# A change to a kernel

A Trainium2 kernel in raw Bass. Each change is traced through the code before it is run; then its result is given, and at the end why.

## The inputs

From the reference program:

~~~python
D_MODEL = 1024
BATCH = 1
SEQ = 1024
DEPTH = 1
CHUNK = 64
D_MLSTM = D_MODEL // 2
D_POOL = D_MODEL - D_MLSTM
N_HEADS = 4
HEAD_DIM = D_MLSTM // N_HEADS
CONV_WIDTH = 4
POOL_WINDOWS = (2, 4, 8, 16)
N_POOL_GROUPS = len(POOL_WINDOWS)
POOL_GROUP_DIM = D_POOL // N_POOL_GROUPS
N_EXPERT_GROUPS = 4
EXPERTS_PER_GROUP = 8
N_EXPERTS = N_EXPERT_GROUPS * EXPERTS_PER_GROUP
TOP_K = 2
D_EXPERT = D_MODEL // 2
MOE_BLOCK = 128
EPS = 1e-6
COL_U = 0
COL_V = COL_U + D_MLSTM
COL_O = COL_V + D_MLSTM
COL_I = COL_O + D_MLSTM
COL_F = COL_I + N_HEADS
COL_P = COL_F + N_HEADS
IN_COLS = COL_P + D_POOL
N_MIXERS = 3
N_HEADS_2 = 16
HEAD_DIM_2 = D_MODEL // N_HEADS_2
Q_BLOCK = 128
SG_CHUNK = 128
SG_WIDTH = D_MODEL
SG_GROUPS = 8
SG_GROUP_DIM = SG_WIDTH // SG_GROUPS
CONV_WIDTH_2 = 31
D_FF = 4 * D_MODEL
N_A = (DEPTH + 2) // N_MIXERS
N_B = (DEPTH + 1) // N_MIXERS
N_C = DEPTH // N_MIXERS
_drawn_inputs = setup_inputs
def setup_inputs(seed=0):
    out = dict(first_inputs(seed))
    for name, value in second_inputs(seed + 1).items():
        if name != "x":
            out[name + "_2"] = value
    return out
def setup_inputs(seed=0):
    import zlib
    import numpy as np
    out = dict(_drawn_inputs(seed))
    spreads = {}
    factors = {'b_igate': 200.0,
     'mlstm_norm_g': 3.845,
     'b_pool': 3.77,
     'b_router_group': 4.393,
     'b_router_expert': 4.141,
     'final_g': 2.733,
     'norm_mix_2': 7.982,
     'fox_q_norm_2': 8.0,
     'fox_k_norm_2': 8.0,
     'norm_mlp_2': 8.0}
    for name, (base, spread) in spreads.items():
        noise = np.random.default_rng([zlib.crc32(name.encode()), seed]).standard_normal(out[name].shape)
        drawn = base * np.exp(spread * noise) if base else spread * noise
        out[name] = jnp.asarray(drawn.astype(out[name].dtype))
    for name, factor in factors.items():
        out[name] = (out[name] * factor).astype(out[name].dtype)
    return out
~~~

## The kernel

This version passes the check below. Parts that the changes do not touch are left out, as marked.

~~~python
from contextlib import ExitStack
import concourse.bass as bass
from concourse import mybir
F32 = mybir.dt.float32
F32R = mybir.dt.float32r
I32 = mybir.dt.int32
U32 = mybir.dt.uint32
BF16 = mybir.dt.bfloat16
ALU = mybir.AluOpType
ACT = mybir.ActivationFunctionType
X = mybir.AxisListType.X
P = 128
S = 1024
D = 1024
TT = S // P
KT = D // P
HALF = 512
EPS = 1e-6
SHIFT_A, SCALE_A, GATE_A, SHIFT_F, SCALE_F, GATE_F = range(6)
# ... lines 20 to 30 left out
MINB = S * 2 // P
MAXB = S * 2 // P + NE
HF = 16
DH = 64
PAIRS = HF // 2
FF = 4096
FB = FF // HALF
def build(nc, a, out):
    top = ExitStack()
    with top:
        def sbuf(ctx, name, shape, dt=F32):
            return ctx.enter_context(nc.sbuf_tensor(name, shape, dt))
        sems = []
        def phase(f, *more, free=True):
            def sem(name):
                sems.append(nc.alloc_semaphore(name))
                return sems[-1]
            f(nc, a, sbuf, sem, psum, bank, ident, ones, mhalf, mods, *more)
            if free:
                nc.clear_and_free_semaphores(sems)
                nc.all_engine_barrier()
                sems.clear()
        psum = top.enter_context(nc.psum_tensor("psum", [P, 8, HALF], F32))
        bank = [psum[:, i, :] for i in range(8)]
        ident = sbuf(top, "ident", [P, P])
        ones = sbuf(top, "ones", [P, P])
        mhalf = sbuf(top, "minus_half", [P, 1])
        mods = nc.dram_tensor("modulation_rows", [12, D], F32, kind="Internal").ap()
        normed_dram = nc.dram_tensor("normed_rows", [S, D], F32, kind="Internal").ap()
        moe_dram = nc.dram_tensor("expert_rows", [MAXB * P, D], F32, kind="Internal").ap()
        f_dram = nc.dram_tensor("log_forget_sums", [HF, S], F32, kind="Internal").ap()
        heads_dram = nc.dram_tensor("heads_outputs", [D, S], F32, kind="Internal").ap()
        rows_dram = (nc.dram_tensor("decay_rows", [TT, HM * P], F32, kind="Internal").ap(),
                     nc.dram_tensor("inter_rows", [TT, HM * P], F32, kind="Internal").ap(),
                     nc.dram_tensor("state_decays", [1, TT * HM], F32, kind="Internal").ap())
        x1_dram = nc.dram_tensor("first_residual", [S, D], F32, kind="Internal").ap()
        x2_dram = nc.dram_tensor("second_residual", [S, D], F32, kind="Internal").ap()
        with ExitStack() as xs:
            chosen = (sbuf(xs, "group_logits", [P, TT, 8]), sbuf(xs, "group_max", [P, TT, 8]), sbuf(xs, "expert_max", [P, TT, 8]),
                      sbuf(xs, "expert_onehot", [P, 2, TT, NE], BF16), sbuf(xs, "membership", [P, TT, NE], BF16), sbuf(xs, "iota_32", [P, NE]))
            phase(mixer, x1_dram, normed_dram, moe_dram, rows_dram, chosen)
            phase(moe, x1_dram, normed_dram, moe_dram, x2_dram, chosen)
# ... lines 73 to 82 stand in the diff
    DM = HM * P
    decay_dram, inter_dram, aprev_dram = rows_dram
    gl8, gm8, em8, oh, mem, io = chosen
    with ExitStack() as ctx:
        ucT = sbuf(ctx, "ucT", [P, HM, S])
        sgo = sbuf(ctx, "sigmoid_oT", [P, HM, S])
        vaug = sbuf(ctx, "v_aug", [P, TT, HM, P + 1])
        yT = sbuf(ctx, "yT", [P, 2 * HM, S])
        pcol = sbuf(ctx, "param_cols", [P, 40])
        zrow = sbuf(ctx, "gate_rows", [P, 2, S])
        bif = sbuf(ctx, "gate_bias", [HM, 2])
        hTh = sbuf(ctx, "mix_hT_high", [P, KT, S], F32R)
        hTl = sbuf(ctx, "mix_hT_low", [P, KT, S], F32R)
# ... lines 96 to 100 left out
        sq = sbuf(ctx, "x_square", [P, D])
        stat = sbuf(ctx, "x_stat", [P, TT, 2])
# ... lines 103 to 127 left out
        hrow, gain, shift = ucT[:, 0:2, :], ucT[:, 2, :], ucT[:, 3, :]
        spare = vaug[:].rearrange("p t h e -> p (t h e)")[:, 0:4 * D].rearrange("p (r n) -> p r n", r=4)
        mrow = sq[0:1, :]
        wl = [sem("x_w0"), sem("x_w1")]
        s_hi, s_lo, mm, ev, cv, pc, z, s_vt, s_vc, s_sl = [sem("x_" + n) for n in
            ("w_high", "w_low", "proj", "evac", "conv", "pcol", "const", "v_turned", "v_copied", "silu")]
        s_c, s_cs, s_f0, s_b0, s_gr, s_gain, s_shift = [sem("m_" + n) for n in
            ("c_loaded", "c_silu", "first_acc", "first_sums", "gain_row", "gain", "shift")]
# ... lines 136 to 139 left out
        s_x = [sem(f"y_x{n}") for n in range(4)]
        s_sq, s_e, s_rs, s_sc, s_h, s_tr, s_hh, s_hl = [sem("y_" + n) for n in
            ("square", "eps", "rstd", "scaled", "h", "turned", "h_high", "h_low")]
# ... lines 143 to 148 left out
        r_z, r_abs, r_ln, r_ch, r_exp, r_st, r_tr, r_pk = [sem("g_" + n) for n in
            ("mask", "abs", "log", "chain", "exp", "stored", "turned", "columns")]
        s_fix, p_ch, p_sum, p_mm, p_ev = [sem("p_" + n) for n in ("fix", "chain", "summed", "product", "evac")]
# ... lines 152 to 158 left out
        woh, wol = hTh, hTl
        wo_ks = [4, 5, 6, 7, 0, 1, 2, 3]
        hTt = wb[:, 0]
        wo_raw = [acc[:, 0, :], acc[:, 1, :], bt[:, 0, :], bt[:, 1, :], sq[:], hTt.rearrange("p k t -> p (k t)"), acc[:, 0, :], acc[:, 1, :]]
        grow = wb[:, 1].rearrange("p k t -> p (k t)")
        yh, yl = wbh[:, 0], wbh[:, 1]
        gain2, shift2 = grow, zrow[:, 1, :]
        zeros = wbl[:, 0].rearrange("p k t -> p (k t)").bitcast(F32)
        scale2 = hTt.rearrange("p k t -> p (k t)")
        xt, xn = acc, bt
        state = sq[:, 0:HM * (P + 1)].rearrange("p (h e) -> p h e", e=P + 1)
# ... lines 170 to 173 left out
        o_wh, o_wl, o_yh, o_yl, o_ph, o_pl, o_pool, o_mm = [sem("o_" + n) for n in
            ("w_high", "w_low", "y_high", "y_low", "pool_high", "pool_low", "pool_used", "mm")]
# ... lines 176 to 179 left out
        n_x1, n_sq, n_e, n_rs, n_sc, n_xn, n_tr, n_ht, n_lg, n_lc, n_gain, n_ch = [sem("norm_" + n) for n in
# ... lines 181 to 183 left out
        NT = len(tiles)
        first = {kind: [t[0] for t in tiles].index(kind) for kind in "ugpvo"}
# ... lines 186 to 194 left out
        def turned(t):
            b = 4 + 2 * (t % 2)
            return psum[:, b:b + 2, :].rearrange("p b (k t) -> p (b k) t", t=P)
# ... lines 198 to 202 left out
        with nc.Block() as block:
            @block.sync
            def _(sp):
# ... lines 206 to 209 left out
                def x_tile(t):
# ... lines 211 to 213 left out
                    sp.dma_start(xr[:, t % 4, :], a["x"][0, t * P:(t + 1) * P, :]).then_inc(s_x[t % 4], 16)
                def weights(n):
                    kind, m, at = tiles[n]
                    if n >= 2:
                        sp.wait_ge(s_lo, n - 1)
                    if kind == "g":
                        for g in range(2):
                            sp.dma_start(wb[:, n % 2, :, 32 * g:32 * g + HM], w_in_pk[:, :, at + HM * g:at + HM * (g + 1)]).then_inc(wl[n % 2], 16)
                    else:
                        sp.dma_start(wb[:, n % 2], w_in_pk[:, :, at:at + P]).then_inc(wl[n % 2], 16)
# ... lines 224 to 249 left out
                sp.dma_start(spare[:, 3, :], a["norm1_g"].to_broadcast([P, D])).then_inc(s_gr, 16)
# ... lines 251 to 276 left out
                def rows(c):
                    if c >= 1:
                        sp.wait_ge(c_dl, 2 * c - 1)
                    sp.dma_start(negm, decay_dram[c:c + 1, :].to_broadcast([P, DM])).then_inc(d_neg, 16)
                    if c >= 1:
                        if c >= 2:
                            sp.wait_ge(c_qs, c - 1)
                        sp.dma_start(inter, inter_dram[c:c + 1, :].to_broadcast([P, DM])).then_inc(d_int, 16)
                def x_again(c):
                    if c >= 2:
                        sp.wait_ge(d_x1[c % 2], 16 * (c // 2))
                        sp.wait_ge(n_sc, c - 1)
# ... lines 289 to 292 left out
                sp.dma_start(aprb[:], aprev_dram.to_broadcast([P, TT * HM])).then_inc(d_apr, 16)
                sp.wait_ge(s_lo, NT - 1)
                sp.dma_start(grow, mods[GATE_A:GATE_A + 1, :].to_broadcast([P, D])).then_inc(d_gate, 16)
# ... lines 296 to 300 left out
                sp.dma_start(shift2, mods[SHIFT_F:SHIFT_F + 1, :].to_broadcast([P, D])).then_inc(d_rows, 16)
                sp.wait_ge(s_lo, NT)
# ... lines 303 to 308 left out
                sp.dma_start(scale2, mods[SCALE_F:SCALE_F + 1, :].to_broadcast([P, D])).then_inc(d_rows, 16)
                sp.wait_ge(o_wg, 8)
                sp.dma_start(gain2, a["norm2_g"].to_broadcast([P, D])).then_inc(d_rows, 16)
                sp.wait_ge(o_wl, 8)
                x_again(0)
                for i in range(1, TT + 2):
# ... lines 315 to 319 left out
                    if i >= 2:
                        sp.wait_ge(n_xn, i - 1)
                        sp.dma_start(normed_dram[(i - 2) * P:(i - 1) * P, :], xn[:, i % 2, :]).then_inc(d_xn[i % 2], 16)
# ... lines 323 to 329 left out
            def _(pool):
# ... lines 331 to 358 left out
                for g in range(HM):
                    win = 2 << g
                    pool.wait_ge(ev, place[first["p"] + g, 1])
                    src = pp[:, g, :]
                    for j in range(g + 1):
# ... lines 364 to 367 left out
                        src = dst
# ... lines 369 to 429 left out
            def _(act):
# ... lines 431 to 436 left out
                def square(t):
                    act.wait_ge(s_x[t % 4], 16 * (t // 4 + 1))
                    if t >= 1:
                        act.wait_ge(s_sq, t)
                    act.activation(sq[:], xr[:, t % 4, :], ACT.Square, accum_out=stat[:, t, 0:1]).then_inc(s_sq, 1)
# ... lines 442 to 444 left out
                def high(n):
# ... lines 446 to 451 left out
                def evac(n, hf):
                    kind, m, _ = tiles[n]
# ... lines 454 to 460 left out
                    src = bank[2 * (n % 2) + hf]
# ... lines 462 to 556 left out
                for i in range(TT + 2):
# ... lines 558 to 597 left out
                    if i < TT:
# ... lines 599 to 601 left out
                        for h in range(HM):
                            ins = act.activation(hn[:, h * P:(h + 1) * P], num[:, h // 2, h % 2, 0:P], ACT.Square, scale=cst[:, 1, h:h + 1],
                                                 accum_out=cst[:, 2, h:h + 1])
# ... lines 605 to 613 left out
            def _(dve):
                def scaled(t):
# ... lines 616 to 637 left out
                def low(n):
                    dve.wait_ge(s_hi, n + 1)
                    dve.tensor_tensor(wbl[:, n % 2], wb[:, n % 2], wbh[:, n % 2].bitcast(F32), ALU.subtract).then_inc(s_lo, 1)
                def convolve(m):
                    dve.wait_ge(ev, place[m, 1])
                    for j in range(CW):
                        src = uT[:, m, 0:S - j]
# ... lines 645 to 861 left out
                def product(n, hf):
                    at = slice(hf * HALF, (hf + 1) * HALF)
                    for k in range(KT):
                        ins = split_mm(pe, bank[2 * (n % 2) + hf], (wbh[:, n % 2, k, :], wbl[:, n % 2, k, :]), (hTh[:, k, at], hTl[:, k, at]),
                                       k == 0, k == KT - 1)
                    ins.then_inc(mm, 1)
# ... lines 868 to 1036 left out
def moe(nc, a, sbuf, sem, psum, bank, ident, ones, mhalf, mods, x1_dram, normed_dram, moe_dram, x2_out, chosen):
    gl8, gm8, em8, oh, mem, io = chosen
    with ExitStack() as ctx:
# ... lines 1040 to 1045 left out
        stat = sbuf(ctx, "moe_stat", [P, TT, 2])
        WE = KT * DE
        raw = {m: sbuf(ctx, "w_" + m, [P, WE]) for m in ("gate", "up", "down")}
        ld = {m: sem("b_load_" + m) for m in raw}
# ... lines 1050 to 1113 left out
            def over_blocks(eng, body):
                before_last = eng.value_load(npair[0:1, 0:1], min_val=MINB // 2 - 1, max_val=MAXB // 2 - 1)
                with eng.Fori(0, before_last) as i:
                    for u in range(2):
                        body(i * 2 + u, u, 2 if u else 3)
                for u in range(2):
                    body(before_last * 2 + u, u, 1 - u)
                return before_last + 1
# ... lines 1122 to 1399 left out
        with ExitStack() as c2:
# ... lines 1401 to 1407 left out
            s_fg, s_a, s_b, s_m, s_y, s_sq, s_e, s_rs, s_o = [sem("e_" + n) for n in ("gain", "first", "second", "gated", "residual", "square", "eps", "rstd", "out")]
            s_g = [[sem(f"e_gather{k}{u}") for u in range(4)] for k in range(2)]
            s_st = [sem("e_store0"), sem("e_store1")]
            with nc.Block() as block:
                @block.sync
                def _(sp):
                    sp.dma_start(fg[:], a["final_g"].rearrange("(o n) -> o n", o=1).to_broadcast([P, D])).then_inc(s_fg, 16)
                    sp.dma_start(grow[:], mods[GATE_F:GATE_F + 1, :].to_broadcast([P, D])).then_inc(s_fg, 16)
                    for t in range(TT):
                        sp.wait_ge(s_o, t + 1)
                        sp.dma_start(x2_out[t * P:(t + 1) * P, :], xo[:, t % 2, :]).then_inc(s_st[t % 2], 16)
                    for u in range(2):
                        sp.wait_ge(s_st[u], 16 * (TT // 2))
                @block.gpsimd
                def _(pool):
# ... lines 1423 to 1439 left out
                def _(act):
                    def square(t):
                        act.wait_ge(s_y, t + 1)
                        if t >= 1:
                            act.wait_ge(s_sq, t)
                        act.activation(sq[:], x1[:, t, :], ACT.Square, accum_out=stat[:, t, 0:1]).then_inc(s_sq, 1)
                    for t in range(TT):
                        act.wait_ge(s_g[0][t % 4], 16 * (t // 4 + 1))
                        if t >= 2:
                            act.wait_ge(s_y, t - 1)
                        act.activation(yy[:, t % 2, :], r0[:, t % 4, :], ACT.Copy, scale=gate2[:, t, 0:1]).then_inc(s_a, 1)
                        if t >= 1:
                            square(t - 1)
                    square(TT - 1)
                @block.vector
                def _(dve):
# ... lines 1456 to 1474 left out
def split_mm(pe, out, stationary, moving, start, stop):
    (sh, sl), (mh, ml) = stationary, moving
    pe.matmul(out, sh, mh, start=start, stop=False)
    pe.matmul(out, sh, ml, start=False, stop=False)
    return pe.matmul(out, sl, mh, start=False, stop=stop)
def norm_turn(nc, ctx, tag, sbuf, sem, psum, ident, mhalf, gain_row, mods, scale_at, shift_at, hTh, hTl, src, src_dram, ahead=None):
    stat = sbuf(ctx, tag + "_stat", [P, TT, 2])
    sq = sbuf(ctx, tag + "_sq", [P, D])
    xn = sbuf(ctx, tag + "_xn", [P, 2, D])
    gain = sbuf(ctx, tag + "_gain", [P, D])
    scale = sbuf(ctx, tag + "_scale", [P, D])
    shift = sbuf(ctx, tag + "_shift", [P, D])
    s_ld = [sem(tag + "_load0"), sem(tag + "_load1")]
    s_sq, s_e, s_rs, s_sc, s_xn, s_tr, s_hi, s_lo, s_rows, s_gain = [sem(tag + "_" + n) for n in
        ("square", "eps", "rstd", "scaled", "normed", "turned", "high", "low", "mod_rows", "gain")]
    ring = src.shape[1]
    def turned(t):
        return psum[:, 2 * (t % 2):2 * (t % 2) + 2, :].rearrange("p b (k t) -> p (b k) t", t=P)
    with nc.Block() as block:
        @block.sync
        def _(sp):
            sp.dma_start(gain[:], gain_row.to_broadcast([P, D])).then_inc(s_rows, 16)
            sp.dma_start(scale[:], mods[scale_at:scale_at + 1, :].to_broadcast([P, D])).then_inc(s_rows, 16)
            sp.dma_start(shift[:], mods[shift_at:shift_at + 1, :].to_broadcast([P, D])).then_inc(s_rows, 16)
            if ahead:
                ahead(sp)
            if src_dram is not None:
                for t in range(TT):
                    if t >= ring:
                        sp.wait_ge(s_sc, t - ring + 1)
                        sp.wait_ge(s_sq, t - ring + 1)
                    sp.dma_start(src[:, t % ring, :], src_dram[t * P:(t + 1) * P, :]).then_inc(s_ld[t % 2], 16)
        @block.scalar
        def _(act):
            def high(t):
                act.wait_ge(s_tr, t + 1)
                act.activation(hTh[:, :, t * P:(t + 1) * P], turned(t), ACT.Copy).then_inc(s_hi, 1)
            for t in range(TT):
                if src_dram is not None:
                    act.wait_ge(s_ld[t % 2], 16 * (t // 2 + 1))
                if t >= 1:
                    act.wait_ge(s_sq, t)
                act.activation(sq[:], src[:, t % ring, :], ACT.Square, accum_out=stat[:, t, 0:1]).then_inc(s_sq, 1)
                if t >= 2:
                    high(t - 2)
            high(TT - 2)
            high(TT - 1)
        @block.gpsimd
        def _(pool):
            for t in range(TT):
                pool.wait_ge(s_sq, t + 1)
                pool.tensor_scalar(stat[:, t, 0:1], stat[:, t, 0:1], 1.0 / D, EPS, ALU.mult, ALU.add).then_inc(s_e, 1)
                pool.wait_ge(s_e, t + 1)
                pool.tensor_tensor(stat[:, t, 1:2], stat[:, t, 0:1], mhalf[:], ALU.pow).then_inc(s_rs, 1)
        @block.vector
        def _(dve):
# ... lines 1531 to 1537 left out
            def low(t):
# ... lines 1539 to 1549 left out
        def _(pe):
            for t in range(TT):
                pe.wait_ge(s_xn, t + 1)
                if t >= 2:
                    pe.wait_ge(s_lo, t - 1)
                for k in range(KT):
                    ins = pe.transpose(turned(t)[:, k, :], xn[:, t % 2, k:D:KT], ident[:])
                ins.then_inc(s_tr, 1)
def attention(nc, a, sbuf, sem, psum, bank, ident, ones, mhalf, mods, x2_dram, f_dram, o_dram):
    w_pk = a["fox_w_in_2"][0].rearrange("(p k) n -> p k n", k=KT)
    with ExitStack() as outer:
        hTh = sbuf(outer, "fox_hT_high", [P, KT, S], F32R)
        hTl = sbuf(outer, "fox_hT_low", [P, KT, S], F32R)
# ... lines 1563 to 1565 left out
        with ExitStack() as c2:
# ... lines 1567 to 1572 left out
            with nc.Block() as block:
                @block.sync
                def _(sp):
                    sp.wait_ge(s_z, 1)
                    sp.dma_start(wf[:, :, 0:HF], w_pk[:, :, 3 * D:3 * D + HF]).then_inc(s_wf, 16)
                    sp.dma_start(fb[:], a["fox_b_f_2"][0].rearrange("(h o) -> h o", o=1)).then_inc(s_wf, 16)
                    sp.wait_ge(s_ch, 7)
                    sp.dma_start(f_dram, fr[:, 1, :]).then_inc(s_st, 16)
                    sp.wait_ge(s_st, 16)
                @block.gpsimd
                def _(pool):
                    pool.memset(wf[:], 0.0).then_inc(s_z, 1)
                @block.tensor
                def _(pe):
                    pe.wait_ge(s_wl, 1)
                    for hf in range(2):
                        at = slice(hf * HALF, (hf + 1) * HALF)
                        for k in range(KT):
                            ins = split_mm(pe, bank[4 + hf], (wfh[:, k, :], wfl[:, k, :]), (hTh[:, k, at], hTl[:, k, at]), k == 0, k == KT - 1)
                        ins.then_inc(s_f, 1)
                @block.scalar
                def _(act):
                    act.wait_ge(s_wf, 32)
                    act.activation(wfh[:], wf[:], ACT.Copy).then_inc(s_wh, 1)
                    act.wait_ge(s_ch, 3)
                    act.activation(fr[:, 1, :], fr[:, 1, :], ACT.Exp, scale=-1.0).then_inc(s_ch, 1)
                    act.wait_ge(s_ch, 4)
                    act.activation(fr[:, 1, :], fr[:, 1, :], ACT.Ln, bias=1.0).then_inc(s_ch, 1)
                @block.vector
                def _(dve):
                    dve.wait_ge(s_wh, 1)
                    dve.tensor_tensor(wfl[:], wf[:], wfh[:].bitcast(F32), ALU.subtract).then_inc(s_wl, 1)
                    for hf in range(2):
                        dve.wait_ge(s_f, hf + 1)
                        dve.tensor_scalar(fr[:, 0, hf * HALF:(hf + 1) * HALF], bank[4 + hf][0:HF, :], fb[:], None, ALU.add).then_inc(s_ch, 1)
                    dve.wait_ge(s_ch, 2)
                    dve.scalar_tensor_tensor(fr[:, 1, :], fr[:, 0, :], -1.0, fr[:, 0, :], ALU.mult, ALU.max).then_inc(s_ch, 1)
                    dve.wait_ge(s_ch, 5)
                    dve.scalar_tensor_tensor(fr[:, 2, :], fr[:, 0, :], 0.0, fr[:, 1, :], ALU.min, ALU.subtract).then_inc(s_ch, 1)
                    dve.wait_ge(s_ch, 6)
                    dve.tensor_tensor_scan(fr[:, 1, :], fr[:, 2, :], fr[:, 2, :], 0.0, ALU.add, ALU.bypass).then_inc(s_ch, 1)
        with ExitStack() as c2:
# ... lines 1615 to 1617 left out
            NT = PAIRS * TT
            NB = NT // 2
            w = sbuf(c2, "w_qkv", [P, KT // 2, W3])
            wh = sbuf(c2, "w_qkv_high", [P, KT, W3], F32R)
            wl = sbuf(c2, "w_qkv_low", [P, KT, W3], F32R)
# ... lines 1623 to 1627 left out
            sq = sbuf(c2, "qk_square", [P, 2, 2 * P])
# ... lines 1629 to 1641 left out
            rows = (slice(0, DH), slice(DH, P))
# ... lines 1643 to 1647 left out
            s_t, s_hi, s_lo, s_pv = sem("a_turned"), sem("a_turned_high"), sem("a_turned_low"), sem("a_pv")
# ... lines 1649 to 1675 left out
            with nc.Block() as block:
                @block.sync
                def _(sp):
# ... lines 1679 to 1708 left out
                def _(pool):
# ... lines 1710 to 1728 left out
                def _(pe):
# ... lines 1730 to 1848 left out
                def _(act):
                    def high_weights(m):
# ... lines 1851 to 1854 left out
                        act.activation(wh[:, 4 * c:4 * c + 4, :], w[:], ACT.Copy).then_inc(s_wh, 1)
                    def exp(n, u):
# ... lines 1857 to 1860 left out
                        act.activation(probs(n, u), probs(n, u), ACT.Exp, scale=-1.0, bias=mn[:, j % 4:j % 4 + 1],
                                       accum_out=rs[:, j % 4:j % 4 + 1]).then_inc(s_ex, 1)
                    def high_probs(n, b):
# ... lines 1864 to 1870 left out
                        act.activation(pTh[:, y % 2, 0:width], bank[5 + z % 2][:, 0:width], ACT.Copy).then_inc(s_hi, 1)
                    def copy_out(n):
# ... lines 1873 to 1879 left out
                        act.activation(o[rows[h], 2 * g * P:2 * (g + 1) * P], bank[7][rows[1 - h], half:half + 2 * P], ACT.Copy).then_inc(s_oc, 1)
                    def rows_out(q):
# ... lines 1882 to 1887 left out
                        act.activation(qk[:, q % 4, :], bank[4][:, 0:2 * P], ACT.Copy).then_inc(s_raw, 1)
                        act.activation(va[:, i % 2, t, :].rearrange("p (a d) -> p a d", d=DH)[:, 0:4:3, :],
                                       bank[4][:, 2 * P:W3].rearrange("p (h d) -> p h d", d=DH), ACT.Copy).then_inc(s_vh, 1)
                    def square(m):
                        if not 0 <= m < NB:
                            return
                        act.wait_ge(s_raw, 2 * m + 2)
                        if m >= 1:
                            act.wait_ge(s_ss, m)
                        act.activation(sq[:], qk[:, 2 * (m % 2):2 * (m % 2) + 2, :], ACT.Square).then_inc(s_sq, 1)
                    def high_batch(m):
# ... lines 1899 to 1903 left out
                        src = bank[5 + z % 2]
# ... lines 1905 to 1909 left out
                        ins.then_inc(s_hi, 1)
# ... lines 1911 to 1950 left out
                def _(dve):
                    def low_weights(m):
                        c = m % 2
                        dve.wait_ge(s_wh, m + 1)
                        dve.tensor_tensor(wl[:, 4 * c:4 * c + 4, :], w[:], wh[:, 4 * c:4 * c + 4, :].bitcast(F32), ALU.subtract).then_inc(s_wl, 1)
# ... lines 1956 to 1981 left out
                    def low_probs(n, b):
# ... lines 1983 to 1986 left out
                        dve.wait_ge(s_hi, z + 1)
                        dve.tensor_tensor(pTl[:, y % 2, 0:width], bank[5 + z % 2][:, 0:width], pTh[:, y % 2, 0:width].bitcast(F32), ALU.subtract).then_inc(s_lo, 1)
                    def add_out(n):
# ... lines 1990 to 1995 left out
                        dve.tensor_tensor(o[rows[h], at], o[rows[h], at], bank[7][rows[h], half:half + 2 * P], ALU.add).then_inc(s_o, 1)
                    def v_low(q):
                        if not 0 <= q < NT:
                            return
                        i, t = divmod(q, TT)
                        dve.wait_ge(s_vh, q + 1)
                        v = va[:, i % 2, t, :].rearrange("p (a d) -> p a d", d=DH)
                        dve.tensor_tensor(v[:, 1:3, :], bank[4][:, 2 * P:W3].rearrange("p (h d) -> p h d", d=DH), v[:, 0:4:3, :].bitcast(F32), ALU.subtract).then_inc(s_vl, 1)
                    def sums(m):
                        if not 0 <= m < NB:
# ... lines 2006 to 2009 left out
                        dve.tensor_reduce(ss[:, m % 2, :], sq[:].rearrange("p t (x d) -> p (t x) d", d=DH), X, ALU.add).then_inc(s_ss, 1)
                    def normed(m):
                        if not 0 <= m < NB:
# ... lines 2013 to 2015 left out
                        dve.tensor_tensor(at, at, ss[:, m % 2, :].unsqueeze(2).to_broadcast([P, 8, DH]), ALU.mult).then_inc(s_qn, 1)
                    def low_batch(m):
                        if not 0 <= m < NB:
                            return
                        i, c = divmod(m, 4)
                        z = z_batch[m]
                        at = slice(2 * c * P, 2 * (c + 1) * P)
                        src = bank[5 + z % 2]
                        dve.wait_ge(s_hi, z + 1)
                        for h in range(2):
                            dve.scalar_tensor_tensor(qs[rows[1 - h], i % 2, h, at], src[rows[h], 0:2 * P], gq[rows[h], 2:3],
                                                     qs[rows[h], i % 2, h, at].bitcast(F32), ALU.mult, ALU.subtract)
                            ins = dve.scalar_tensor_tensor(kl[rows[h], i % 2, h, at], src[rows[h], 2 * P:HALF], gq[rows[h], 1:2],
                                                           kh[rows[h], i % 2, h, at].bitcast(F32), ALU.mult, ALU.subtract)
                        ins.then_inc(s_lo, 1)
# ... lines 2031 to 2035 left out
                    for n in heads:
# ... lines 2037 to 2082 left out
                        low_probs(n + 2, 1)
                        inverted(n + 3, 0)
                        v_low(n + 10)
                        inverted(n + 3, 1)
# ... lines 2087 to 2168 stand in the diff
        w2l = sbuf(c2, "w_mlp_out_low", [P, 2, D], F32R)
        gTh = sbuf(c2, "hiddenT_high", [P, 2, S], F32R)
# ... lines 2171 to 2180 stand in the diff
                    body(i * 2 + u, u, False)
            for u in range(2):
                body(NB - 2 + u, u, u == 1)
# ... lines 2184 to 2189 stand in the diff
                    sp.wait_ge(s_w1l, n + 2)
                    sp.sem_inc(s_own, 1)
                    sp.dma_start(w1[:], w1_d[:, :, bass.ds(n * W + W, W)]).then_inc(l1, 16)
                    sp.wait_ge(s_w2l, n + 2)
                    sp.sem_inc(s_own, 1)
                    sp.dma_start(w2[:], w2_d[:, bass.ds(n * 2 + 2, 2), :]).then_inc(l2, 16)
                over_blocks(sp, load)
                for t in range(TT):
# ... lines 2198 to 2216 stand in the diff
                        if j == 0:
                            pe.wait_ge(s_gl, n * 4 + 2 + 4)
                        if t == 4 and hf == 0:
                            pe.wait_ge(s_gl, n * 4 + 4 + 4)
                        pe.wait_ge(s_r, n * NO + j + 1)
                        for m in range(2):
# ... lines 2223 to 2232 stand in the diff
                def step(n, u, last):
                    act.wait_ge(s_w2s, n + 1)
                    act.wait_ge(s_o, n * NO + 1)
                    act.activation(w2h[:], w2[:], ACT.Copy).then_inc(s_w2h, 1)
                    for g in range(5):
# ... lines 2238 to 2240 left out
                            act.activation(rl[:, g % 2, :], bank[g], ACT.Relu).then_inc(s_rl, 1)
                        if g >= 1:
                            m, hf = groups[g - 1]
                            act.wait_ge(s_sq, n * 4 + g + 2)
# ... lines 2245 to 2251 stand in the diff
                dve.sem_inc(s_w1l, 1)
                dve.sem_inc(s_w2l, 1)
# ... lines 2254 to 2259 stand in the diff
                def step(n, u, last):
                    dve.wait_ge(l2, n * 16 + 16)
                    dve.tensor_tensor(w2[:], w2[:], grow[:].unsqueeze(1).to_broadcast([P, 2, D]), ALU.mult).then_inc(s_w2s, 1)
                    dve.wait_ge(s_w2h, n + 1)
                    dve.tensor_tensor(w2l[:], w2[:], w2h[:].bitcast(F32), ALU.subtract).then_inc(s_w2l, 1)
                    for g in range(5):
                        if g < 4:
                            dve.wait_ge(s_rl, n * 4 + g + 5)
                            dve.wait_ge(s_gl, n * 4 + g + 3)
                            dve.tensor_tensor(gf[:, g % 2, :], rl[:, g % 2, :], rl[:, g % 2, :], ALU.mult).then_inc(s_sq, 1)
                        if g >= 1:
                            m, hf = groups[g - 1]
                            dve.wait_ge(s_gh, n * 4 + g)
                            dve.tensor_tensor(gTl[:, m, hf * HALF:(hf + 1) * HALF], gf[:, (g - 1) % 2, :],
                                              gTh[:, m, hf * HALF:(hf + 1) * HALF].bitcast(F32), ALU.subtract).then_inc(s_gl, 1)
                    for j in range(NO):
                        t, hf = divmod(j, 2)
                        at = slice(hf * HALF, (hf + 1) * HALF)
                        if j == NO // 2 and not last:
# ... lines 2279 to 2285 stand in the diff
    import concourse.bacc as bacc
    import numpy as np
    from concourse.bass_utils import run_bass_kernel_spmd
    nc = bacc.Bacc("TRN2", target_bir_lowering=False, num_devices=1)
# ... lines 2290 to 2296 left out
    out = nc.dram_tensor("out", [1, S, D], F32, kind="ExternalOutput").ap()
    build(nc, aps, out)
    return run_bass_kernel_spmd(nc, [arrays], core_ids=[0]).results[0]["out"]
~~~

## The check

Each version is built for the chip and then run in the instruction-level simulator with its race detector on. The run must end, and the outputs must be finite and agree with the reference within bounds. A version can fail by a data race, a semaphore race, a deadlock, NaN or inf, wrong values, a read of memory that it has not written, or a refusal by the build. The simulator fills memory that was never written with NaN and refuses most reads of bytes that still belong to an earlier tile.

## Change 1, to the kernel above

~~~diff
--- before.py
+++ after.py
@@ -73,10 +73,9 @@
         phase(attention, x2_dram, f_dram, heads_dram, free=False)
         with ExitStack() as xs:
             x3 = sbuf(xs, "x3", [P, TT, D])
-            phase(fox_out, x2_dram, heads_dram, x3, free=False)
             hTh = sbuf(xs, "hT_high", [P, KT, S], F32R)
             hTl = sbuf(xs, "hT_low", [P, KT, S], F32R)
-            phase(mlp, x3, hTh, hTl, out)
+            phase(fox_out_mlp, x2_dram, heads_dram, x3, hTh, hTl, out)
 def mixer(nc, a, sbuf, sem, psum, bank, ident, ones, mhalf, mods, x1_dram, normed_dram, moe_dram, rows_dram, chosen):
     w_in = a["w_in"][0]
     w_in_pk = w_in.rearrange("(p k) n -> p k n", k=KT)
@@ -2087,82 +2086,28 @@
                         share(n + 3, 0)
                         low_probs(n + 2, 2)
                         share(n + 3, 1)
-def fox_out(nc, a, sbuf, sem, psum, bank, ident, ones, mhalf, mods, x2_dram, o_dram, x3):
-    with ExitStack() as c2:
-        ld = {m: sbuf(c2, "fox_out_" + m, [P, 2, S]) for m in ("o", "w")}
-        hi = {m: sbuf(c2, "fox_out_" + m + "_high", [P, KT, S], F32R) for m in ("o", "w")}
-        lo = {m: sbuf(c2, "fox_out_" + m + "_low", [P, KT, S], F32R) for m in ("o", "w")}
-        mix = sbuf(c2, "fox_mix", [P, 2, HALF])
-        grow = sbuf(c2, "fox_gate_row", [P, D])
-        src = {"o": o_dram.rearrange("(k p) n -> p k n", p=P), "w": a["fox_w_out_2"][0].rearrange("(k p) n -> p k n", p=P)}
-        s_ld = {m: [sem("p_load_" + m + "0"), sem("p_load_" + m + "1")] for m in ld}
-        s_x, s_hi, s_lo, s_m, s_g, s_r = [sem("p_" + n) for n in ("x2", "high", "low", "mm", "gated", "residual")]
-        with nc.Block() as block:
-            @block.sync
-            def _(sp):
-                for k in range(KT):
-                    if k >= 2:
-                        sp.wait_ge(s_lo, 2 * (k - 1))
-                    for m in ("o", "w"):
-                        sp.dma_start(ld[m][:, k % 2, :], src[m][:, k, :]).then_inc(s_ld[m][k % 2], 16)
-                sp.dma_start(grow[:], mods[6 + GATE_A:7 + GATE_A, :].to_broadcast([P, D])).then_inc(s_x, 16)
-                sp.dma_start(x3[:], x2_dram.rearrange("(t p) n -> p t n", p=P)).then_inc(s_x, 16)
-            @block.scalar
-            def _(act):
-                for k in range(KT):
-                    for m in ("o", "w"):
-                        act.wait_ge(s_ld[m][k % 2], 16 * (k // 2 + 1))
-                        act.activation(hi[m][:, k, :], ld[m][:, k % 2, :], ACT.Copy).then_inc(s_hi, 1)
-            @block.tensor
-            def _(pe):
-                def product(j, b, k):
-                    t, hf = divmod(j, 2)
-                    rows, at = slice(t * P, (t + 1) * P), slice(hf * HALF, (hf + 1) * HALF)
-                    return split_mm(pe, bank[b], (hi["o"][:, k, rows], lo["o"][:, k, rows]), (hi["w"][:, k, at], lo["w"][:, k, at]), k == 0, k == KT - 1)
-                for k in range(KT):
-                    pe.wait_ge(s_lo, 2 * k + 2)
-                    for j in range(TT):
-                        ins = product(j, j, k)
-                        if k == KT - 1:
-                            ins.then_inc(s_m, 1)
-                for j in range(TT, 2 * TT):
-                    pe.wait_ge(s_g, j - TT + 1)
-                    for k in range(KT):
-                        ins = product(j, j - TT, k)
-                    ins.then_inc(s_m, 1)
-            @block.vector
-            def _(dve):
-                for k in range(KT):
-                    for n, m in enumerate(("o", "w")):
-                        dve.wait_ge(s_hi, 2 * k + n + 1)
-                        dve.tensor_tensor(lo[m][:, k, :], ld[m][:, k % 2, :], hi[m][:, k, :].bitcast(F32), ALU.subtract).then_inc(s_lo, 1)
-                dve.wait_ge(s_x, 32)
-                for j in range(2 * TT):
-                    t, hf = divmod(j, 2)
-                    at = slice(hf * HALF, (hf + 1) * HALF)
-                    dve.wait_ge(s_m, j + 1)
-                    if j >= 2:
-                        dve.wait_ge(s_r, j - 1)
-                    dve.tensor_tensor(mix[:, j % 2, :], bank[j % TT], grow[:, at], ALU.mult).then_inc(s_g, 1)
-                    dve.wait_ge(s_g, j + 1)
-                    dve.tensor_tensor(x3[:, t, at], x3[:, t, at], mix[:, j % 2, :], ALU.add).then_inc(s_r, 1)
-def mlp(nc, a, sbuf, sem, psum, bank, ident, ones, mhalf, mods, x3, hTh, hTl, out):
+def fox_out_mlp(nc, a, sbuf, sem, psum, bank, ident, ones, mhalf, mods, x2_dram, o_dram, x3, hTh, hTl, out):
     W = 2 * P
     NB = FF // W
     NO = 2 * TT
+    o_d = o_dram.rearrange("(k p) n -> p k n", p=P)
+    w_d = a["fox_w_out_2"][0].rearrange("(k p) n -> p k n", p=P)
+    w1_d = a["w_mlp_in_2"][0].rearrange("(p k) n -> p k n", k=KT)
+    w2_d = a["w_mlp_out_2"][0].rearrange("(f p) n -> p f n", p=P)
     with ExitStack() as c2:
         w1 = sbuf(c2, "w_mlp_in", [P, KT, W])
+        stat = sbuf(c2, "n_stat", [P, TT, 2])
+        with ExitStack() as early:
+            wh = sbuf(early, "fox_w_out_high", [P, KT, D], F32R)
+            wl = sbuf(early, "fox_w_out_low", [P, KT, D], F32R)
+            xn = sbuf(early, "n_xn", [P, 2, D])
+            mix = sbuf(early, "fox_mix", [P, 2, HALF])
+            grow = sbuf(early, "fox_gate_row", [P, D])
+            gain = sbuf(early, "n_gain", [P, D])
+            shift = sbuf(early, "n_shift", [P, D])
+            sq = sbuf(early, "n_sq", [P, D])
         w2 = sbuf(c2, "w_mlp_out", [P, 2, D])
-        grow = sbuf(c2, "mlp_gate_row", [P, D])
-        l1, l2, s_gr = sem("h_w1"), sem("h_w2"), sem("h_gate_row")
-        w1_d = a["w_mlp_in_2"][0].rearrange("(p k) n -> p k n", k=KT)
-        w2_d = a["w_mlp_out_2"][0].rearrange("(f p) n -> p f n", p=P)
-        def first_weights(sp):
-            sp.dma_start(w1[:], w1_d[:, :, 0:W]).then_inc(l1, 16)
-            sp.dma_start(w2[:], w2_d[:, 0:2, :]).then_inc(l2, 16)
-            sp.dma_start(grow[:], mods[6 + GATE_F:7 + GATE_F, :].to_broadcast([P, D])).then_inc(s_gr, 16)
-        with ExitStack() as c3:
-            norm_turn(nc, c3, "n", sbuf, sem, psum, ident, mhalf, a["norm_mlp_2"], mods, 6 + SCALE_F, 6 + SHIFT_F, hTh, hTl, x3, None, first_weights)
+        frow = sbuf(c2, "mlp_gate_row", [P, D])
         w1h = sbuf(c2, "w_mlp_in_high", [P, 2, KT, W], F32R)
         w1l = sbuf(c2, "w_mlp_in_low", [P, 2, KT, W], F32R)
         w2h = sbuf(c2, "w_mlp_out_high", [P, 2, D], F32R)
@@ -2171,10 +2116,20 @@
         gTl = sbuf(c2, "hiddenT_low", [P, 2, S], F32R)
         rl = sbuf(c2, "relu", [P, 2, HALF])
         gf = sbuf(c2, "relu_squared", [P, 2, HALF])
+        wraw = w1[:].rearrange("p k n -> p (k n)").rearrange("p (u n) -> p u n", u=2)
+        oraw = xn
+        o_t, w_t = (hTh, hTl), (wh, wl)
+        s_lo_, s_lw_ = [sem("p_load_o0"), sem("p_load_o1")], [sem("p_load_w0"), sem("p_load_w1")]
+        s_x, s_row, s_hi, s_lo, s_m, s_g, s_res = [sem("p_" + n) for n in ("x2", "rows", "high", "low", "mm", "gated", "residual")]
+        n_gain, n_sq, n_e, n_rs, n_sc, n_sh, n_tr, n_hi, n_lo = [sem("n_" + n) for n in
+            ("gain", "square", "eps", "rstd", "scaled", "shifted", "turned", "high", "low")]
+        l1, l2, s_gr = sem("h_w1"), sem("h_w2"), sem("h_gate_row")
         s_own, s_out = sem("h_carrier"), sem("h_stored")
         s_w1h, s_w1l, s_w2s, s_w2h, s_w2l = [sem("h_" + n) for n in ("w1_high", "w1_low", "w2_scaled", "w2_high", "w2_low")]
         s_h, s_rl, s_sq, s_gh, s_gl, s_o, s_r = [sem("h_" + n) for n in ("hidden", "relu", "squared", "g_high", "g_low", "out", "residual")]
         groups = [(0, 0), (1, 0), (0, 1), (1, 1)]
+        def turned(t):
+            return psum[:, 4 + 2 * (t % 2):6 + 2 * (t % 2), :].rearrange("p b (k t) -> p (b k) t", t=P)
         def over_blocks(eng, body):
             with eng.Fori(0, NB // 2 - 1) as i:
                 for u in range(2):
@@ -2184,6 +2139,22 @@
         with nc.Block() as block:
             @block.sync
             def _(sp):
+                for k in range(KT):
+                    if k >= 2:
+                        sp.wait_ge(s_lo, 2 * (k - 1))
+                    sp.dma_start(oraw[:, k % 2, :], o_d[:, k, :]).then_inc(s_lo_[k % 2], 16)
+                    sp.dma_start(wraw[:, k % 2, :], w_d[:, k, :]).then_inc(s_lw_[k % 2], 16)
+                    if k == 2:
+                        sp.dma_start(grow[:], mods[6 + GATE_A:7 + GATE_A, :].to_broadcast([P, D])).then_inc(s_row, 16)
+                        sp.dma_start(gain[:], a["norm_mlp_2"].to_broadcast([P, D])).then_inc(s_row, 16)
+                        sp.dma_start(sq[:], mods[6 + SCALE_F:7 + SCALE_F, :].to_broadcast([P, D])).then_inc(s_row, 16)
+                        sp.dma_start(shift[:], mods[6 + SHIFT_F:7 + SHIFT_F, :].to_broadcast([P, D])).then_inc(s_row, 16)
+                sp.dma_start(x3[:], x2_dram.rearrange("(t p) n -> p t n", p=P)).then_inc(s_x, 16)
+                sp.wait_ge(s_lo, 2 * KT)
+                sp.dma_start(w1[:], w1_d[:, :, 0:W]).then_inc(l1, 16)
+                sp.wait_ge(s_m, NO)
+                sp.dma_start(w2[:], w2_d[:, 0:2, :]).then_inc(l2, 16)
+                sp.dma_start(frow[:], mods[6 + GATE_F:7 + GATE_F, :].to_broadcast([P, D])).then_inc(s_gr, 16)
                 def load(n, u, last):
                     if last:
                         return
@@ -2198,19 +2169,66 @@
                     sp.wait_ge(s_r, (NB - 1) * NO + 2 * t + 2 + 4)
                     sp.dma_start(out[0, t * P:(t + 1) * P, :], x3[:, t, :]).then_inc(s_out, 16)
                 sp.wait_ge(s_out, 16 * TT)
+            @block.gpsimd
+            def _(pool):
+                for t in range(TT):
+                    pool.wait_ge(n_sq, t + 1)
+                    pool.tensor_scalar(stat[:, t, 0:1], stat[:, t, 0:1], 1.0 / D, EPS, ALU.mult, ALU.add).then_inc(n_e, 1)
+                    pool.wait_ge(n_e, t + 1)
+                    pool.tensor_tensor(stat[:, t, 1:2], stat[:, t, 0:1], mhalf[:], ALU.pow).then_inc(n_rs, 1)
             @block.tensor
             def _(pe):
                 pe.sem_inc(s_h, 1)
                 pe.sem_inc(s_o, 1)
+                def mixed(j, b, k):
+                    t, hf = divmod(j, 2)
+                    rows, at = slice(t * P, (t + 1) * P), slice(hf * HALF, (hf + 1) * HALF)
+                    return split_mm(pe, bank[b], (hTh[:, k, rows], hTl[:, k, rows]), (wh[:, k, at], wl[:, k, at]), k == 0, k == KT - 1)
+                def turn_rows(t):
+                    pe.wait_ge(n_sh, t + 1)
+                    if t >= 2:
+                        pe.wait_ge(n_lo, t - 1)
+                    for k in range(KT):
+                        ins = pe.transpose(turned(t)[:, k, :], xn[:, t % 2, k:D:KT], ident[:])
+                    ins.then_inc(n_tr, 1)
+                for k in range(KT):
+                    pe.wait_ge(s_lo, 2 * k + 2)
+                    for j in range(TT):
+                        ins = mixed(j, j, k)
+                        if k == KT - 1:
+                            ins.then_inc(s_m, 1)
+                for j in range(TT, NO):
+                    pe.wait_ge(s_g, j - TT + 1 if j < TT + 4 else j - 3)
+                    for k in range(KT):
+                        ins = mixed(j, (j - TT) % 4, k)
+                    ins.then_inc(s_m, 1)
+                    if j == TT + 2:
+                        turn_rows(0)
+                        turn_rows(1)
+                    if j == TT + 4:
+                        turn_rows(2)
+                        turn_rows(3)
+                    if j == TT + 5:
+                        turn_rows(4)
+                    if j == TT + 6:
+                        turn_rows(5)
+                turn_rows(6)
                 def products(n, u, last):
+                    first = isinstance(n, int) and n == 0
                     pe.wait_ge(s_w1l, n + 2)
                     for g, (m, hf) in enumerate(groups):
+                        if first:
+                            pe.wait_ge(n_lo, 4 + 4 * hf)
+                            if hf == 0:
+                                pe.wait_ge(s_g, NO - 3 + g)
                         pe.wait_ge(s_rl, n * 4 + g + 1)
                         at = slice(hf * HALF, (hf + 1) * HALF)
                         for k in range(KT):
                             ins = split_mm(pe, bank[g], (w1h[:, u, k, m * P:(m + 1) * P], w1l[:, u, k, m * P:(m + 1) * P]),
                                            (hTh[:, k, at], hTl[:, k, at]), k == 0, k == KT - 1)
                         ins.then_inc(s_h, 1)
+                        if first and g == 1:
+                            turn_rows(TT - 1)
                     pe.wait_ge(s_w2l, n + 2)
                     for j in range(NO):
                         t, hf = divmod(j, 2)
@@ -2223,10 +2241,25 @@
                             ins = split_mm(pe, bank[4 + j % 4], (gTh[:, m, t * P:(t + 1) * P], gTl[:, m, t * P:(t + 1) * P]),
                                            (w2h[:, m, hf * HALF:(hf + 1) * HALF], w2l[:, m, hf * HALF:(hf + 1) * HALF]), m == 0, m == 1)
                         ins.then_inc(s_o, 1)
-                over_blocks(pe, products)
+                products(0, 0, False)
+                products(1, 1, False)
+                with pe.Fori(1, NB // 2 - 1) as i:
+                    for u in range(2):
+                        products(i * 2 + u, u, False)
+                for u in range(2):
+                    products(NB - 2 + u, u, u == 1)
             @block.scalar
             def _(act):
                 act.sem_inc(s_rl, 4)
+                def square(t):
+                    act.wait_ge(s_res, 2 * t + 2)
+                    if t >= 1:
+                        act.wait_ge(n_sq, t)
+                    act.activation(sq[:], x3[:, t, :], ACT.Square, accum_out=stat[:, t, 0:1]).then_inc(n_sq, 1)
+                def high_rows(t):
+                    act.wait_ge(n_tr, t + 1)
+                    act.wait_ge(s_m, 2 * t + 2)
+                    act.activation(hTh[:, :, t * P:(t + 1) * P], turned(t), ACT.Copy).then_inc(n_hi, 1)
                 def high1(n, u):
                     act.wait_ge(l1, n * 16 + 16)
                     act.activation(w1h[:, u], w1[:], ACT.Copy).then_inc(s_w1h, 1)
@@ -2245,7 +2278,30 @@
                             act.activation(gTh[:, m, hf * HALF:(hf + 1) * HALF], gf[:, (g - 1) % 2, :], ACT.Copy).then_inc(s_gh, 1)
                     if not last:
                         high1(n + 1, 1 - u)
+                for k in range(KT):
+                    act.wait_ge(s_lo_[k % 2], 16 * (k // 2 + 1))
+                    act.activation(hTh[:, k, :], oraw[:, k % 2, :], ACT.Copy).then_inc(s_hi, 1)
+                    act.wait_ge(s_lw_[k % 2], 16 * (k // 2 + 1))
+                    act.activation(wh[:, k, :], wraw[:, k % 2, :], ACT.Copy).then_inc(s_hi, 1)
+                act.wait_ge(n_gain, 1)
+                square(0)
+                square(1)
+                square(2)
+                square(3)
+                high_rows(0)
+                high_rows(1)
+                square(4)
+                high_rows(2)
+                high_rows(3)
+                square(5)
+                high_rows(4)
+                square(6)
+                high_rows(5)
+                act.wait_ge(s_m, NO)
                 high1(0, 0)
+                high_rows(6)
+                square(7)
+                high_rows(7)
                 over_blocks(act, step)
             @block.vector
             def _(dve):
@@ -2254,6 +2310,26 @@
                 dve.sem_inc(s_sq, 2)
                 dve.sem_inc(s_gl, 4)
                 dve.sem_inc(s_r, 4)
+                def add_mix(t):
+                    for hf in range(2):
+                        j = 2 * t + hf
+                        at = slice(hf * HALF, (hf + 1) * HALF)
+                        dve.wait_ge(s_m, j + 1)
+                        if j >= 2:
+                            dve.wait_ge(s_res, j - 1)
+                        dve.tensor_tensor(mix[:, j % 2, :], bank[j if j < TT else (j - TT) % 4], grow[:, at], ALU.mult).then_inc(s_g, 1)
+                        dve.wait_ge(s_g, j + 1)
+                        dve.tensor_tensor(x3[:, t, at], x3[:, t, at], mix[:, j % 2, :], ALU.add).then_inc(s_res, 1)
+                def scaled_rows(t):
+                    dve.wait_ge(n_rs, t + 1)
+                    if t >= 2:
+                        dve.wait_ge(n_tr, t - 1)
+                    dve.scalar_tensor_tensor(xn[:, t % 2, :], x3[:, t, :], stat[:, t, 1:2], gain[:], ALU.mult, ALU.mult).then_inc(n_sc, 1)
+                    dve.wait_ge(n_sc, t + 1)
+                    dve.tensor_tensor(xn[:, t % 2, :], xn[:, t % 2, :], shift[:], ALU.add).then_inc(n_sh, 1)
+                def low_rows(t):
+                    dve.wait_ge(n_hi, t + 1)
+                    dve.tensor_tensor(hTl[:, :, t * P:(t + 1) * P], turned(t), hTh[:, :, t * P:(t + 1) * P].bitcast(F32), ALU.subtract).then_inc(n_lo, 1)
                 def low1(n, u):
                     dve.wait_ge(s_w1h, n + 1)
                     dve.tensor_tensor(w1l[:, u], w1[:], w1h[:, u].bitcast(F32), ALU.subtract).then_inc(s_w1l, 1)
@@ -2279,7 +2355,40 @@
                             low1(n + 1, 1 - u)
                         dve.wait_ge(s_o, n * NO + j + 2)
                         dve.tensor_tensor(x3[:, t, at], x3[:, t, at], bank[4 + j % 4], ALU.add).then_inc(s_r, 1)
+                for k in range(KT):
+                    dve.wait_ge(s_hi, 2 * k + 1)
+                    dve.tensor_tensor(hTl[:, k, :], oraw[:, k % 2, :], hTh[:, k, :].bitcast(F32), ALU.subtract).then_inc(s_lo, 1)
+                    dve.wait_ge(s_hi, 2 * k + 2)
+                    dve.tensor_tensor(wl[:, k, :], wraw[:, k % 2, :], wh[:, k, :].bitcast(F32), ALU.subtract).then_inc(s_lo, 1)
+                dve.wait_ge(s_row, 64)
+                dve.scalar_tensor_tensor(gain[:], sq[:], 1.0, gain[:], ALU.add, ALU.mult).then_inc(n_gain, 1)
+                dve.wait_ge(n_gain, 1)
+                dve.wait_ge(s_x, 16)
+                add_mix(0)
+                add_mix(1)
+                add_mix(2)
+                add_mix(3)
+                scaled_rows(0)
+                scaled_rows(1)
+                add_mix(4)
+                low_rows(0)
+                low_rows(1)
+                scaled_rows(2)
+                scaled_rows(3)
+                add_mix(5)
+                low_rows(2)
+                low_rows(3)
+                scaled_rows(4)
+                add_mix(6)
+                scaled_rows(5)
+                low_rows(4)
+                low_rows(5)
+                scaled_rows(6)
+                add_mix(7)
                 low1(0, 0)
+                low_rows(6)
+                scaled_rows(7)
+                low_rows(7)
                 dve.wait_ge(s_gr, 16)
                 over_blocks(dve, step)
 def kernel(**inputs):
~~~

### Trace

1. Inventory, in diff order.
   - Build: phases `fox_out` and `mlp` become one, `fox_out_mlp`, with `hTh`/`hTl` passed in.
   - Allocation: `w1` and `stat`; then an inner stack `early` (`wh`, `wl`, `xn`, `mix`, `grow`, `gain`, `shift`, `sq`) closed before `w2`, `frow`, `w1h` and the rest. The mlp gate row is renamed from `grow` to `frow`.
   - Names: `wraw` is a view of `w1`, `oraw` is `xn`. Semaphores `p_*`, `n_*`, `h_*`; `turned(t)` uses banks 4 to 7.
   - SP: head and weight loads, four rows, `x3`, then `w1`, `w2`, `frow`.
   - Pool: rstd chain. PE: `mixed`, `turn_rows`, a special block 0, `Fori(1, 7)`.
   - ACT: highs, `square`, `high_rows`. DVE: lows, `add_mix`, `scaled_rows`, `low_rows`.

2. Space and overlay, in bytes per partition from the start of `early`, taking the freed space as reused in stack order.
   - Early: `wh` 0-32768, `wl` 32768-65536, `xn` 65536-73728, `mix` to 77824, `grow` 77824-81920, `gain` to 86016, `shift` to 90112, `sq` to 94208.
   - Late: `w2` 0-8192, `frow` to 12288, `w1h` to 28672, `w1l` to 45056, `w2h` to 53248, `w2l` to 61440, `gTh` to 69632, `gTl` to 77824, `rl` 77824-81920, `gf` to 86016.
   - With `x3`, `hTh`, `hTl` (98304), `w1` and `stat` (8256) and about 1 KiB on top, the sum is near 201800. The Trainium skill's SBUF page gives about 208 KiB usable (212992), so it fits.

3. Are the staging loads ordered? At k=2 SP waits `s_lo` 2, so both lows of k=0 are done, and each low waited for its high. At k=7 it waits 12. `w1` is loaded over `wraw` after `s_lo` 16. `s_lo_[k % 2]` has one DMA in flight at a time. `s_row` is read only at its total, 64. These hold.

4. Do the first products use their banks safely? j=0..7 fill banks 0..7. j=8 waits `s_g` 1 (bank 0 read), j=11 waits 4, j=12 waits 9 (j=8 read out of bank 0), j=15 waits 12. The DVE expression `j if j < TT else (j - TT) % 4` names the same banks. `turn_rows(0)` writes banks 4,5 after `n_sh` 1, and `scaled_rows(0)` follows `add_mix(3)`, whose own wait reaches `s_g` 8. Banks 4 to 7 are free by then.

5. Does `high_rows` overwrite head columns still needed? It waits `s_m` 2t+2, the second product of row tile t: t=0 needs 2, t=6 needs 14. `low_rows(t)` follows via `n_hi`. `turn_rows(t)` waits `n_lo` t-1, so the pair of banks used by t-2 has been read by both engines. The line `act.wait_ge(s_m, 2 * t + 2)` closes the question.

6. Can the orders deadlock?
   - PE after j=10 needs `n_sh` 2; DVE reaches `scaled_rows(1)` before `add_mix(4)`, and ACT has squared tiles 0 to 3 from `s_res` 8.
   - After j=12, turns 2 and 3 need `n_sh` 4 and `n_lo` 2; DVE supplies them before `add_mix(5)`, which needs only `s_m` 12.
   - After j=13, turn 4 needs `n_sh` 5 and `n_lo` 3, both issued before `add_mix(6)`. `low_rows(5)` needs `high_rows(5)`, behind `square(6)`, which needs `s_res` 14 from `add_mix(6)`, already passed.
   - Tail: `high1(0,0)` needs `s_m` 16; `low1`, `low_rows(6)`, `square(7)` and `scaled_rows(7)` follow. PE runs g=0,1 and then turn 7 (`n_sh` 8); g=2 waits `n_lo` 8. There is no cycle.

7. Are block 0's banks free? g=0 waits `s_g` 13 (j=12, bank 0) and g=1 waits 14. g=2 and 3 have no `s_g` wait. Is bank 2 or 3 still being read? They wait `n_lo` 8, and `low_rows(7)` comes after `add_mix(7)`, which waited `s_g` 16. That also covers the last reads of banks 4 to 7 before the output products. Columns 0:512 need tiles 0 to 3, given by `n_lo` 4.

8. Late writes over early tiles.
   - `w2` and `frow` are loaded after `s_m` 16, when no product reads `wh`. `w1h` and `w1l` are written after the same count, and `w2h`/`w2l` follow them.
   - `gTh` m=1 covers `xn[0]`: ACT has waited `n_tr` 7. `gTl` m=0 covers `xn[1]`: DVE has waited `n_hi` 8, which follows `n_tr` 8.
   - `rl` covers `grow`: ACT waited `s_res` 16 in `square(7)`, so the `add_mix` reads are over. `gf` covers `gain`: DVE waited `n_sc` 8.
   - `sq` held the scale row; ACT writes it only after `n_gain` 1.

9. Who reads each renamed tile? `frow` is written by `sp.dma_start(frow[:], mods[6 + GATE_F:7 + GATE_F, :]...)` and DVE waits `s_gr` 16. The consumer is in the unchanged DVE `step`: `dve.tensor_tensor(w2[:], w2[:], grow[:].unsqueeze(1).to_broadcast([P, 2, D]), ALU.mult)`. No hunk touches that line. Does `grow` still mean the mlp row? In the new function it is bound once, to `sbuf(early, "fox_gate_row", [P, D])`, and loaded from `mods[6 + GATE_A:...]`. No printed line reads `frow`. The name is defined, so Python does not stop.

10. What does that read return? At n=0 ACT's first `rl` write comes after its wait on `s_w2s` 1, so bytes 77824-81920 still hold the attention gate: `w2` is scaled by row GATE_A instead of GATE_F. During n=0 ACT writes `rl` there. At n=1 DVE reads the ReLU outputs of groups 2 and 3 as a gate, and so on to n=15, with values that also differ by partition. The bytes are always written and finite. Hidden values do not depend on `w2`, so nothing feeds back and grows.

11. Is the stray read also a race? At n=1 DVE has passed `s_rl` 0*4+3+5 = 8, so all four ReLUs of block 0 are complete. ACT's next `rl` writes wait for `s_w2s` 2, incremented by that very multiply. Every pair is ordered, so the race detector has nothing to report.

12. Does use through a closed stack fail earlier? `wh`, `xn` and the others are all used that way after `early` closes, and the Trainium skill does not say how the builder treats it. If plain byte addresses are used, as the overlay intends, the code builds. Some risk of a refusal remains.

13. Weighing. Waits, banks, order and space close on the printed lines. The certain fault is the stale name `grow` in DVE `step`: it multiplies `w2` by the attention gate in block 0 and by ReLU data in the 15 later blocks. The whole MLP contribution to `out` should be finite and far off. The forecast is wrong values.

Verdict before the run: it gives wrong values (chance of passing: 3 in 100).

### Result

The version read memory that it had not written, or went out of bounds.

~~~text
RuntimeError: Attempt to read data for sbuf tensor fox_gate_row (id: 152) accessed memory that's potentially conflicting with
  - relu (line 42, 
~~~

## Trying a fix

Step 9 found this fault: the DVE `step` still reads `grow`, which is `fox_gate_row` in the message. Steps 2 and 8 lay `relu` over it, the tile whose bytes the read is refused for. The cut message hides any further tile. The multiply has to read `frow`.

~~~diff
--- before.py
+++ after.py
@@ -2336,5 +2336,5 @@
                 def step(n, u, last):
                     dve.wait_ge(l2, n * 16 + 16)
-                    dve.tensor_tensor(w2[:], w2[:], grow[:].unsqueeze(1).to_broadcast([P, 2, D]), ALU.mult).then_inc(s_w2s, 1)
+                    dve.tensor_tensor(w2[:], w2[:], frow[:].unsqueeze(1).to_broadcast([P, 2, D]), ALU.mult).then_inc(s_w2s, 1)
                     dve.wait_ge(s_w2h, n + 1)
                     dve.tensor_tensor(w2l[:], w2[:], w2h[:].bitcast(F32), ALU.subtract).then_inc(s_w2l, 1)
~~~

`frow` holds the `GATE_F` row, DVE waits `s_gr` 16 before the first block, and no later tile shares its bytes. The other reads of `grow`, in `add_mix`, end before `rl` is first written, because `square(7)` waits `s_res` 16. The patch adds no bytes and no counts. What remains is a second fault in blocks 1 to 15 or in the final output, which the stopped run may have hidden; the waits printed give none. Chance of passing: 92 in 100.

The patched version passed the check.

The run confirms that `frow[:]` in the DVE `step` ends the refused read and that the values agree, so no second fault was hidden behind it. The patch cures the fault by restoring the data the multiply needs. It adds no wait and gives up no overlap and no part of the change. Renaming the two tiles instead would serve equally. The patched version was not run on a chip.

## Why change 1 failed

The deciding rule comes from the check and from the message, which names both tiles: most reads through one tile of bytes that another tile has since written are refused, even where the accesses are ordered and the bytes are finite.

Before the change, `grow` in `mlp` was itself `mlp_gate_row`, so the same line read the right row.

By the code a chip would be harmed too (not run): block 0 scales `w2` by the wrong gate, later blocks by ReLU values.

The trace in hindsight. Steps 9 and 10 found the line and the overlay. The false step is 13, "The forecast is wrong values". Step 10's "The bytes are always written and finite" is true of the bytes, but step 13 took it to mean that the run would reach the output comparison. The simulator also checks which tile the bytes belong to, and step 2's own figures meet that condition by block 1. Step 11 asked only whether the accesses were ordered; ordering does not answer ownership. The run meets the refused read before the comparison of outputs, so that read should have been the forecast.

Step 12 left open whether use of tiles after `early` closes would be refused by the build. The patched version still uses `wh`, `xn` and the others that way and passes, so it is not. Steps 2, 4, 7 and 8, which carry the space, the banks and the late writes, hold.

To carry over. When a tile is renamed, as in this merging of two phases, look up every use of the old name in unchanged code. If the old name now means a tile whose bytes a later tile has overwritten, forecast the refused read before wrong values.
